# A change to a kernel

A Trainium2 kernel in Tile. Each change is traced through the code before it is run; then its result is given, and at the end why.

## The inputs

From the reference program:

~~~python
D_MODEL = 1024
BATCH = 1
SEQ = 128
DEPTH = 2
DEC_BATCH = 1
DEC_SEQ = 256
PAST_LEN = 128
GRID_W = 64
N_HEADS = 8
QK_NOPE = 64
QK_ROPE = 32
V_HEAD = 64
Q_LORA = 384
KV_LORA = 256
AXIS_ROPE = QK_ROPE // 2
ROPE_THETA = 10000.0
Q_BLOCK = 128
W_CONF = D_MODEL // 4
CONF_K = 31
W_SC = D_MODEL // 4
SC_K = 3
W_FN = D_MODEL // 4
FN_GROUPS = 4
FN_GROUP_W = W_FN // FN_GROUPS
N_BRANCH = 4
FF_HIDDEN = ((8 * D_MODEL // 3 + 255) // 256) * 256
EPS = 1e-6
OFF_QA = 0
OFF_KVA = OFF_QA + Q_LORA
OFF_CONF = OFF_KVA + KV_LORA + QK_ROPE
OFF_SC = OFF_CONF + 2 * W_CONF
OFF_FN = OFF_SC + 3 * W_SC
OFF_GATE = OFF_FN + W_FN
IN_COLS = OFF_GATE + N_BRANCH * D_MODEL
kernel_name = 'hybrid_mla_conv_fourier_diffusion_step'
_drawn_inputs = setup_inputs
def setup_inputs(seed: int = 0) -> dict:
    key = jax.random.key(seed)
    ks = iter(jax.random.split(key, 40))
    def nrm(shape, scale):
        return jax.random.normal(next(ks), shape, jnp.float32) * scale
    def gain(shape):
        return 1.0 + nrm(shape, 0.02)
    d = D_MODEL
    return {
        'x_prompt': nrm((BATCH, SEQ, d), 1.0),
        'x_sample': nrm((DEC_BATCH, DEC_SEQ, d), 1.0),
        'cache_ckv': nrm((DEC_BATCH, DEPTH, PAST_LEN, KV_LORA), 1.0),
        'cache_krope': nrm((DEC_BATCH, DEPTH, PAST_LEN, QK_ROPE), 1.0),
        'c': nrm((DEC_BATCH, d), 1.0),
        'c_ctx': nrm((d,), 1.0),
        'w_ada': nrm((DEPTH, d, 6 * d), 0.5 * d ** -0.5),
        'b_ada': nrm((DEPTH, 6 * d), 0.01),
        'g_norm1': gain((DEPTH, d)),
        'g_norm2': gain((DEPTH, d)),
        'w_in': nrm((DEPTH, d, IN_COLS), d ** -0.5),
        'g_qa': gain((DEPTH, Q_LORA)),
        'w_qb': nrm((DEPTH, Q_LORA, N_HEADS * (QK_NOPE + QK_ROPE)), Q_LORA ** -0.5),
        'g_kva': gain((DEPTH, KV_LORA)),
        'w_kvb': nrm((DEPTH, KV_LORA, N_HEADS * (QK_NOPE + V_HEAD)), KV_LORA ** -0.5),
        'w_o_mla': nrm((DEPTH, N_HEADS * V_HEAD, d), (N_HEADS * V_HEAD) ** -0.5),
        'w_conf_dw': nrm((DEPTH, CONF_K, W_CONF), CONF_K ** -0.5),
        'b_conf_dw': nrm((DEPTH, W_CONF), 0.01),
        'g_conf_ln': gain((DEPTH, W_CONF)),
        'b_conf_ln': nrm((DEPTH, W_CONF), 0.01),
        'w_conf_pw': nrm((DEPTH, W_CONF, d), W_CONF ** -0.5),
        'w_sc_conv': nrm((DEPTH, SC_K, W_SC), SC_K ** -0.5),
        'w_sc_out': nrm((DEPTH, W_SC, d), W_SC ** -0.5),
        'w_fn': nrm((DEPTH, W_FN, d), W_FN ** -0.5),
        'w_out': nrm((DEPTH, d, d), d ** -0.5),
        'w_ffn_gate': nrm((DEPTH, d, FF_HIDDEN), d ** -0.5),
        'w_ffn_up': nrm((DEPTH, d, FF_HIDDEN), d ** -0.5),
        'w_ffn_down': nrm((DEPTH, FF_HIDDEN, d), FF_HIDDEN ** -0.5),
        'g_final': gain((d,)),
    }
def setup_inputs(seed=0):
    import zlib
    import numpy as np
    out = dict(_drawn_inputs(seed))
    spreads = {}
    factors = {'cache_ckv': 5.12,
     'cache_krope': 8.0,
     'b_ada': 3.076,
     'g_norm1': 2.845,
     'g_norm2': 6.742,
     'g_qa': 8.0,
     'g_kva': 7.691,
     'b_conf_dw': 23.988,
     'g_conf_ln': 53.297,
     'b_conf_ln': 182.823,
     'g_final': 20.052}
    for name, (base, spread) in spreads.items():
        noise = np.random.default_rng([zlib.crc32(name.encode()), seed]).standard_normal(out[name].shape)
        drawn = base * np.exp(spread * noise) if base else spread * noise
        out[name] = __import__('jax').numpy.asarray(drawn.astype(out[name].dtype))
    for name, factor in factors.items():
        out[name] = (out[name] * factor).astype(out[name].dtype)
    return out
~~~

## The kernel

This version passes the check below. Parts that the changes do not touch are left out, as marked.

~~~python
from collections import deque
from contextlib import ExitStack
import numpy as np
import concourse.bass as bass
import concourse.tile as tile
from concourse import mybir
from concourse._compat import with_exitstack
from concourse.masks import make_identity
F32 = mybir.dt.float32
F32R = mybir.dt.float32r
AF = mybir.ActivationFunctionType
ALU = mybir.AluOpType
AX = mybir.AxisListType
D = 1024
DEPTH = 2
TP = 128
TS = 256
TT = TP + TS
NH = 8
FF = 2816
EPS = 1e-6
THIRDS = ((0, 7), (7, 14), (14, 22))
ADA_GAP, ADA_RUN = 2, 4
PE_MODS = ((0, 2), (0, 4))
ROWS = ((((0, 3), (0, 5)), 0, -23, 0.62), (((1, 1), (1, 0), (1, 4), (1, 3)), 0, 18, 0.75),
        (((1, 2), (1, 5)), 1, -23, 0.62))
ROW_PAUSE = (-2, 15)
ROW_COST = 1.2
FIRST_PREP = ("p1 w p2", "p3 s0 s1", "w s2 s3", "s4", "p6 w p7 s5", "s6 s7")
FN_ADA = (0, 2, 2, 0, 1, 1, 2, 0)
N_RAW = 7
N_SPLIT = 4
AHEAD = 2
GATE_BUDGET = 2.2
BRANCHES = ((3, "w_fn", 2, 1), (2, "w_sc_out", 2, 0), (0, "w_o_mla", 4, 5), (1, "w_conf_pw", 2, 2))
QB = (("r", (0, 1, 2, 3)), ("n", (0, 1)), ("n", (2, 3)), ("r", (4, 5, 6, 7)), ("n", (4, 5)), ("n", (6, 7)))
N_R = 30
N_F = 18
C_P, C_S, C_FOLD = 256, 386, 902
KR_COLS = 640 + np.arange(32)
PP = slice(0, TP)
SS = slice(TP, TT)
def _rope_perm():
    d = np.arange(32)
    return np.where(d % 16 < 8, d + 8, d - 8)
def _first_cols():
    tiles = [t * 128 + np.arange(128) for t in range(5)]
    tiles.append(np.concatenate([KR_COLS, KR_COLS, KR_COLS, KR_COLS[_rope_perm()]]))
    return tiles + [1952 + t * 128 + np.arange(128) for t in range(2)]
# ... lines 50 to 52 left out
    def win(c0):
        return c0 + ar
    def tile8(tag, w, cols):
        for k in range(8):
            out.append((tag, w, l, k, cols))
    def k_outer(tag, tiles):
        for k in range(6):
            for w, cols in tiles:
                out.append((tag, w, l, k, cols))
        for w, cols in tiles:
            for k in (6, 7):
                out.append((tag, w, l, k, cols))
    k_outer("ko", [("w_in", cols) for cols in _first_cols()[:5]])
    for tag, c0, tiles in (("fn", 1952, (0, 1)), ("conf", 672, (2, 3))):
# ... lines 67 to 144 left out
class _Slots:
    def __init__(self, pool, n, shape, dt, name):
        self.free = deque(pool.tile(shape, dt, name=f"{name}{i}") for i in range(n))
    def get(self):
        return self.free.popleft()
    def put(self, *ts):
        self.free.extend(ts)
class _Stream:
    def __init__(self, nc, ws, plan, raw_p, split_p, on_ada, before_chunk, mid_chunk):
        self.nc, self.ws, self.items = nc, ws, plan
        self.raw_p, self.split_p = raw_p, split_p
# ... lines 156 to 161 left out
        self.raw = {}
# ... lines 163 to 168 left out
    def _width(self, i):
        it = self.items[i]
        return 128 * len(it[1]) if it[0] == "m" else 1024
    def _first_unread(self):
        i = self.pos
        limit = self.mains[self.n_split] if self.n_split < len(self.mains) else len(self.items)
        while i < len(self.items) and self.items[i][0] == "m" and i < limit:
            i += 1
        return i
    def load(self):
        top = min(self._first_unread() + N_RAW, len(self.items))
        while self.n_dma < top:
            i = self.n_dma
            n = self._width(i)
            t = self.raw_p.tile([128, 1024], F32, name="raw")
# ... lines 184 to 190 left out
    def _hi(self):
        i = self.mains[self.n_split]
        self.load()
        r = self.raw[i]
        hi = self.split_p.tile([128, 1024], F32R, name="whi")
        n = slice(0, self._width(i))
        self.nc.scalar.copy(hi[:, n], r[:, n])
        self.halves[i] = [hi]
    def _split(self, parts=1):
        i = self.mains[self.n_split]
        if i not in self.halves:
            self._hi()
        hi, r, w = self.halves[i][0], self.raw.pop(i), self._width(i)
        lo = self.split_p.tile([128, 1024], F32R, name="wlo")
        for n in (slice(j * w // parts, (j + 1) * w // parts) for j in range(parts)):
            self.nc.vector.tensor_tensor(out=lo[:, n], in0=r[:, n], in1=hi[:, n].bitcast(F32), op=ALU.subtract)
        self.halves[i].append(lo)
        self.n_split += 1
    def split_next(self, parts=1):
        self.load()
        self._split(parts)
    def split_first(self):
        r = self.raw.pop(self.mains[0])
        hi, lo = (self.split_p.tile([128, 1024], F32R, name=n) for n in ("whi", "wlo"))
        self.halves[self.mains[0]] = [hi, lo]
        self.n_split = 1
        for n in (slice(0, 512), slice(512, 1024)):
            self.nc.scalar.copy(hi[:, n], r[:, n])
            yield
            self.nc.vector.tensor_tensor(out=lo[:, n], in0=r[:, n], in1=hi[:, n].bitcast(F32), op=ALU.subtract)
            yield
    def used(self):
        if self.b >= 4 and not self.mid_done:
            self.mid_done = True
            self.mid_chunk()
        if self.m < 7 or self.n_split == len(self.mains):
            return
        i = self.mains[self.n_split]
        self.load()
        if i in self.raw and self.issued[i] < self.m - 1 and i not in self.halves and self.n_split < self.m + AHEAD + 1:
            self._hi()
    def adas(self, most=99):
        while most and self.pos < len(self.items) and self.items[self.pos][0] != "m":
            most -= 1
            self.load()
            self.on_ada(self.items[self.pos], self.raw.pop(self.pos))
            self.pos += 1
# ... lines 238 to 256 left out
    def block(self, tag, width=1):
        if self.b == self.end:
            self.chunk()
        b = self.b
        assert self.blocks[b][0] == tag, (self.blocks[b][:4], tag)
        self.b += width
        return tuple(t[:, b * 128:(b + width) * 128] for t in self.cur)
class _Tasks:
    def __init__(self):
        self.q = deque()
        self.turn = 0
        self.last = 0
    def add(self, fn, cost=1.0, delay=1, name=None):
        self.q.append((fn, cost, delay, name))
    def first(self, fn, cost=1.0):
        self.q.appendleft((fn, cost, 0, None))
    def run(self, budget):
        self.turn += 1
        fresh = budget >= 0
        while self.q and self.turn >= self.last + self.q[0][2] and (fresh or self.q[0][1] <= budget):
            fn, cost, _, _ = self.q.popleft()
            fn()
            budget -= cost
            fresh = False
            self.last = self.turn
        return budget
    def until(self, name):
        while any(t[3] == name for t in self.q):
            self.q.popleft()[0]()
        self.last = self.turn
@with_exitstack
def kernel_body(ctx: ExitStack, tc: tile.TileContext, ws, xin, vec, cv, cc, kr, wkr, tab_d, dft_d,
# ... lines 289 to 292 left out
    const = ctx.enter_context(tc.tile_pool(name="const", bufs=1))
    raw_p = ctx.enter_context(tc.tile_pool(name="raw_p", bufs=N_RAW))
    split_p = ctx.enter_context(tc.tile_pool(name="split_p", bufs=N_SPLIT))
    act_p = ctx.enter_context(tc.tile_pool(name="act_p", bufs=1))
    soft_p = ctx.enter_context(tc.tile_pool(name="soft_p", bufs=2))
    small = ctx.enter_context(tc.tile_pool(name="small", bufs=8))
    ps_acc = ctx.enter_context(tc.tile_pool(name="ps_acc", bufs=3, space=bass.MemoryType.PSUM))
    ps_s = ctx.enter_context(tc.tile_pool(name="ps_s", bufs=2, space=bass.MemoryType.PSUM))
    ps_t = ctx.enter_context(tc.tile_pool(name="ps_t", bufs=2, space=bass.MemoryType.PSUM))
    ps_a = ctx.enter_context(tc.tile_pool(name="ps_a", bufs=1, space=bass.MemoryType.PSUM))
    F = _Slots(act_p, N_F, [128, 400], F32, "f")
    R = _Slots(act_p, N_R, [128, 386], F32R, "r")
    x = const.tile([128, 8, TT], F32, name="x")
    vecs = const.tile([128, vec.shape[1]], F32, name="vecs")
    tab = const.tile([128, 2, TS], F32, name="tab")
    dft = const.tile([128, C_FOLD + 128], F32, name="dft")
    kr_w = const.tile([128, 8, 32], F32, name="kr_w")
    ident = const.tile([128, 128], F32, name="ident")
    ones = {n: const.tile([128, 128], F32, name=f"ones{n}") for n in (1024, 256)}
    ones_r = {n: const.tile([128, 128], F32R, name=f"onesr{n}") for n in (1024, 256)}
    fold_r = const.tile([128, 128], F32R, name="fold_r")
    eps, eps_h = (const.tile([128, 1], F32, name=n) for n in ("eps", "eps_h"))
    silu_c = const.tile([128, 8, 32], F32, name="silu_c")
    c_tmp = const.tile([128, 2, 8, 2], F32, name="c_tmp")
    mod = const.tile([128, DEPTH, 6, 8, 2], F32, name="mod")
    bias0 = const.tile([128, 8, 2], F32, name="bias0")
    gqa_s = const.tile([128, DEPTH, 3], F32, name="gqa_s")
    dw_h = const.tile([128, DEPTH, 2, 31], F32, name="dw_h")
    ln_h = const.tile([128, 2, DEPTH, 2], F32, name="ln_h")
    kT = const.tile([128, NH, 512], F32, name="kT")
    v_sb = const.tile([128, 4, 512], F32, name="v_sb")
    c_row = kT[:, 0:4, :].rearrange("p a b -> p (a b)")
    junk = kT[:, 4:8, :].rearrange("p a b -> p (a b)")
    cpad = [const.tile([128, 429], F32, name=f"cpad{i}") for i in range(2)]
    spad = [const.tile([128, 387], F32, name=f"spad{i}") for i in range(2)]
    def vv(name, *shape):
        o, n = V0[name]
        a = vecs[:, o:o + n]
        if len(shape) == 2:
            return a.rearrange("p (a b) -> p a b", a=shape[0])
        if len(shape) == 3:
            return a.rearrange("p (a b c) -> p a b c", a=shape[0], b=shape[1])
        return a
# ... lines 336 to 345 left out
    c_in = vv("c", 8, 2)
    dve, act, pe, pool = nc.vector, nc.scalar, nc.tensor, nc.gpsimd
    AT = slice(0, TT)
    HALVES = ((PP, 0), (SS, 1))
    def mm(out, lhsT, rhs, start=True, stop=True):
        pe.matmul(out, lhsT=lhsT, rhs=rhs, start=start, stop=stop)
    def mm3(out, w, m, start, stop, n=AT):
        mm(out, w[0], m[0][:, n], start, False)
        mm(out, w[0], m[1][:, n], False, False)
        mm(out, w[1], m[0][:, n], False, stop)
    def tt(out, a, b, op):
        dve.tensor_tensor(out=out, in0=a, in1=b, op=op)
    def ts(out, a, s, op):
        dve.tensor_scalar(out=out, in0=a, scalar1=s, scalar2=None, op0=op)
    def stt(out, a, s, b, op0, op1):
        dve.scalar_tensor_tensor(out=out, in0=a, scalar=s, in1=b, op0=op0, op1=op1)
    def actf(out, a, func, **k):
        act.activation(out=out, in_=a, func=func, **k)
    def tables(name):
        act.preload_act_table_set(name)
    def new_acc():
        return ps_acc.tile([128, 512], F32, name="acc")
    def new_s():
        return ps_s.tile([128, 512], F32, name="sps")
    def new_t():
        return ps_t.tile([128, 512], F32, name="tps")
    def sub_hi(src, hi, lo, n=AT):
        tt(lo[:, n], src, hi[:, n].bitcast(F32), ALU.subtract)
    def split(src, n=AT):
        hi, lo = R.get(), R.get()
        act.copy(hi[:, n], src)
        sub_hi(src, hi, lo, n)
        return hi, lo
    held = []
    def hold(*fns):
        old, held[:] = list(held), fns
        for fn in old:
            fn()
    def split_hi(src, n=AT):
        hi, lo = R.get(), R.get()
        act.copy(hi[:, n], src)
        return (hi, lo), lambda: sub_hi(src, hi, lo, n)
    urgent, tasks, slow, fourier = (_Tasks() for _ in range(4))
    budget = [2.0]
    attn_at, attn_slot = {}, [0]
    ada_ps = [None]
    sh_pad = [None]
    def on_ada(item, raw):
        k = item[-1]
        if item[0] == "d":
            on_row(item, raw)
            return
        if k == 0:
            ada_ps[0] = ps_a.tile([128, 512], F32, name="adaps")
        ps = ada_ps[0]
        if item[0] == "h":
            for e in range(2):
                for j in range(4):
                    mm(ps[32 * j:32 * j + 32, 0:128], silu_c[:, 2 * k + e, :],
                       raw[:, 512 * e + 128 * j:512 * e + 128 * j + 128], k + e == 0, 2 * k + e == 7)
            if k == 3:
                urgent.add(lambda: ada_end(item, ps), 0.5, 0)
            return
        n = 256
        lhsT = sh_pad[0][:, 32 * k:32 * k + 32] if item[0] == "b" else silu_c[:, k, :]
        for j in range(4):
            mm(ps[32 * j:32 * j + 32, 0:n], lhsT, raw[:, n * j:n * j + n], k == 0, k == 7)
        if k == 7:
            if item[0] == "b":
                F.put(sh_pad[0])
            urgent.add(lambda: ada_end(item, ps), 0.5, 0)
    rows_ready = []
    n_rows = [0]
    def c_rows():
        rows_ready.clear()
        nc.sync.dma_start(out=c_row, in_=cv[:, :].rearrange("r d -> (r d)").partition_broadcast(128))
    def c_rows_tanh():
        actf(junk, c_row, AF.Tanh, scale=0.5)
    def c_rows_silu(r):
        z = c_row[:, r * D:(r + 1) * D]
        stt(z, junk[:, r * D:(r + 1) * D], 1.0, z, ALU.add, ALU.mult)
        rows_ready.append(r)
    def on_row(item, raw):
        _, l, p, t = item
        assert len(rows_ready) == 2
        n_rows[0] += 1
        for r in range(2):
            dve.scalar_tensor_tensor(out=junk[:, 0:D], in0=raw, scalar=0.5, in1=c_row[:, r * D:(r + 1) * D],
                                     op0=ALU.mult, op1=ALU.mult, accum_out=mod[:, l, p, t, r:r + 1])
        if t == 7:
            m = mod[:, l, p]
            tt(m, m, b_ada[:, l, p, :, None].to_broadcast([128, 8, 2]), ALU.add)
            mod_end(l, p, m)
    def mod_end(l, p, m, t=slice(0, 8)):
        if p in (1, 4):
            g = g_norm[1 if p == 1 else 2][:, l, t, None].to_broadcast([128, t.stop - t.start, 2])
            stt(m, m, 1.0, g, ALU.add, ALU.mult)
        elif p == 2:
            ts(m, m, 0.5, ALU.mult)
# ... lines 445 to 460 left out
        _, l, p, _ = item
# ... lines 462 to 464 left out
           b_ada[:, l, p, :, None].to_broadcast([128, 8, 2]), ALU.add)
        mod_end(l, p, m)
    def pad_shift(m):
        t = F.get()
        sh_pad[0] = t
        pool.memset(t[:, 0:256], 0.0)
        pool.tensor_copy(t[:, 0:256].rearrange("p (k c) -> p k c", c=32)[:, :, 0:2], m)
    def before_chunk():
        urgent.run(9.0)
        for fn in attn_at.get((attn_slot[0], "pe"), ()):
            fn()
    def mid_chunk():
        fourier.run(0.0)
        for fn in attn_at.get((attn_slot[0], "use"), ()):
            fn()
        attn_slot[0] += 1
        left = tasks.run(budget[0])
        if budget[0] >= 0:
            left -= ROW_COST * n_rows[0]
        n_rows[0] = 0
        slow.run(max(left, 0.0) if budget[0] >= 0 else -1.0)
    st = _Stream(nc, ws, plan, raw_p, split_p, on_ada, before_chunk, mid_chunk)
    def proj(tag, hs, out):
        n = len(hs)
        for k in range(n):
            mm3(out, st.block(tag), hs[k], k == 0, k == n - 1)
            st.used()
    def add_sq(src, acc):
        sq = F.get()
        actf(sq[:, AT], src, AF.Square)
        if acc is None:
            return sq
        tt(acc[:, AT], acc[:, AT], sq[:, AT], ALU.add)
        F.put(sq)
        return acc
    def halves(acc, scale=1.0):
        hi, lo = R.get(), R.get()
        actf(hi[:, AT], acc[:, AT], AF.Copy, scale=scale)
        if scale == 1.0:
            sub_hi(acc[:, AT], hi, lo)
        else:
            stt(lo[:, AT], acc[:, AT], scale, hi[:, AT].bitcast(F32), ALU.mult, ALU.subtract)
        F.put(acc)
        return hi, lo
    def mm2(out, w, m, n=AT):
        mm(out, w, m[0][:, n], True, False)
        mm(out, w, m[1][:, n], False, True)
    def rstd_a(m, n, ps):
        mm2(ps[:, AT], ones_r[n], m)
        R.put(*m)
        y, a = F.get(), F.get()
        actf(a[:, AT], ps[:, AT], AF.Ln, bias=eps[:, 0:1])
        actf(y[:, AT], a[:, AT], AF.Exp, scale=-0.5)
        return y, a, ps
    def rstd_b(s):
        y, a, ps = s
        tt(a[:, AT], y[:, AT], y[:, AT], ALU.mult)
        stt(a[:, AT], ps[:, AT], EPS, a[:, AT], ALU.add, ALU.mult)
        dve.tensor_scalar(out=a[:, AT], in0=a[:, AT], scalar1=-0.5, scalar2=1.5, op0=ALU.mult, op1=ALU.add)
        tt(y[:, AT], y[:, AT], a[:, AT], ALU.mult)
        F.put(a)
        return y
    norm = {}
    tail = []
    def mods(l, which):
        return (mod[:, l, 1], mod[:, l, 0]) if which == 1 else (mod[:, l, 4], mod[:, l, 3])
    def scale_x(o, src, dst, A):
        for n, j in HALVES:
            ts(dst[:, n], src[:, n], A[:, o, j:j + 1], ALU.mult)
    def x_done(o, l, which):
# ... lines 535 to 541 left out
        A, B = mods(l, which)
# ... lines 543 to 554 left out
        def add():
            if o == 0:
                norm["ss"] = sq
            else:
                tt(norm["ss"][:, AT], norm["ss"][:, AT], sq[:, AT], ALU.add)
                F.put(sq)
# ... lines 561 to 564 left out
    def h_hi(k, B):
        hi = R.get()
        for n, j in HALVES:
            actf(hi[:, n], norm["xa", k][:, n], AF.Identity, bias=B[:, k, j:j + 1])
        return hi, R.get()
    def h_lo(k, B, hi, lo):
        t = norm.pop(("xa", k))
        for n, j in HALVES:
            stt(lo[:, n], t[:, n], B[:, k, j:j + 1], hi[:, n].bitcast(F32), ALU.add, ALU.subtract)
        F.put(t)
    def make_h(k, B):
        both = h_hi(k, B)
        h_lo(k, B, *both)
        return both
    def finish(i, rstd, eng):
        t = norm["xa", i]
        eng.tensor_tensor(out=t[:, AT], in0=t[:, AT], in1=rstd[:, AT], op=ALU.mult)
    def rope_products(g, ps, w2):
        for j in range(4):
            mm(ps[32 * j:32 * j + 32, w2], kr_w[:, 4 * g + j, :], norm["xa", 4 * g + j][:, w2], g == 0, g == 1)
    def outer_psum():
        return [new_acc() for _ in range(3)] + [new_s() for _ in range(2)] + [new_t()]
    def k_outer(l, which, evac):
        ps = outer_psum()
        w2 = slice(0, TT + 2)
        B = mods(l, which)[1]
        h = []
        n_t = 6 if which == 2 else 5
        for k in range(6):
            for t in range(n_t):
                mm3(ps[t][:, w2], st.block("ko"), norm["xs", k], k == 0, False, w2)
                st.used()
                if (k, t) == (1, 3):
                    state = rstd_a(norm.pop("ss"), 1024, new_t())
                elif (k, t) == (2, 0):
                    rstd = rstd_b(state)
# ... lines 601 to 621 left out
    def first_outer(lat, fn):
        ps = outer_psum()
        A, B = mods(0, 1)
        w0 = []
        def first_products(t):
            m = norm["xs", 0]
            w0.append(st.block("ko"))
            mm(ps[t][:, AT], w0[t][0], m[0][:, AT], True, False)
            if t == 4:
                for i in range(5):
                    mm(ps[i][:, AT], w0[i][0], m[1][:, AT], False, False)
                for i in range(5):
                    mm(ps[i][:, AT], w0[i][1], m[0][:, AT], False, False)
        def raw(ps):
            u = F.get()
            act.copy(u[:, AT], ps[:, AT])
            return u
        for k in range(6):
            for t in range(5):
# ... lines 641 to 647 left out
                if (k, t) == (3, 2):
                    st.adas()
                    urgent.run(9.0)
                    prep(4)
                    prep(5)
# ... lines 653 to 668 left out
        ps = [new_acc() for _ in range(2)]
        h = []
        for k in range(8):
            xs = norm.pop(("xs", k))
            for t in range(2):
                mm3(ps[t][:, AT], st.block("fn"), xs, k == 0, k == 7)
                st.used()
            R.put(*xs)
            st.adas(FN_ADA[k])
            if k == 0:
                rstd = rstd_b(rstd_a(norm.pop("ss"), 1024, new_t()))
            elif k == 2:
                urgent.run(9.0)
                for i in range(4, 8):
                    finish(i, rstd, pool)
# ... lines 684 to 691 left out
        for t in range(2):
            fn.append(raw(ps[t]))
        yield h
        urgent.run(9.0)
        h.extend([make_h(i, B) for i in (4, 5)])
        yield
        h.extend([make_h(i, B) for i in (6, 7)])
        pad_shift(B)
        for u in [lat[t] for t in range(5)] + fn:
            pool.tensor_tensor(out=u[:, AT], in0=u[:, AT], in1=rstd[:, AT], op=ALU.mult)
        F.put(rstd)
        yield
    def bias_of(ps):
        b = small.tile([128, 2], F32, name="bias")
        dve.tensor_copy(b, ps[:, TT:TT + 2])
        return b
    ctx_in = {}
    def load_ctx(l):
        rows_ready.clear()
        nc.sync.dma_start(out=kT[64:96, :, TP:2 * TP], in_=kr[l][:, None, :].to_broadcast([32, NH, TP]))
        ctx_in[l] = F.get()
        nc.sync.dma_start(out=ctx_in[l][:, 0:256], in_=cc[l])
    def start():
        act.dma_start(out=vecs, in_=vec)
        def load_x(a, b):
            for k in range(a, b):
                nc.sync.dma_start(out=x[:, k, :], in_=xin[:, k, :])
        def consts():
            load_ctx(0)
            nc.sync.dma_start(out=tab, in_=tab_d)
            nc.sync.dma_start(out=dft, in_=dft_d)
        for i, a, b in ((4, 0, 2), (5, 2, 4), (8, 4, 5), (11, 5, 8)):
            st.extra[i] = lambda a=a, b=b: load_x(a, b)
        st.extra[14] = lambda: nc.sync.dma_start(out=kr_w, in_=wkr[0])
        st.extra[30] = consts
        st.load()
# ... lines 728 to 744 left out
        ts(ln_h[:, 1], b_ln, 0.5, ALU.mult)
        warm_ps = new_t()
        warm(warm_ps, 8)
        for _ in range(4):
# ... lines 749 to 752 left out
        next(w)
        urgent.run(9.0)
        prep(0)
        for _ in w:
            pass
    def first_prep(k):
        for fn in FIRST_PREP[k].split():
            if fn == "w":
                st.split_next()
            else:
                (prep if fn[0] == "p" else square)(int(fn[1]))
    def warm(ps, n):
        for _ in range(n):
            mm(ps[:, 0:128], ones[1024], ones[1024])
    def prep(o):
        A = mod[:, 0, 1]
        hi, lo = norm["xs", o] = R.get(), R.get()
        for n, j in HALVES:
            actf(hi[:, n], x[:, o, n], AF.Copy, scale=A[:, o, j:j + 1])
        for n, j in HALVES:
            stt(lo[:, n], x[:, o, n], A[:, o, j:j + 1], hi[:, n].bitcast(F32), ALU.mult, ALU.subtract)
    def square(o):
        sq = F.get()
        actf(sq[:, AT], x[:, o, :], AF.Square)
        if o == 0:
            norm["ss"] = sq
        else:
            acc = norm["ss"]
            pool.tensor_tensor(out=acc[:, AT], in0=acc[:, AT], in1=sq[:, AT], op=ALU.add)
            F.put(sq)
    def mixers(l):
# ... lines 784 to 788 left out
        def add_bias(u, b):
            for n, j in HALVES:
                ts(u[:, n], u[:, n], b[:, j:j + 1], ALU.add)
        def evac_first(t, ps, rstd):
            u = F.get()
            lat[t] = u
            if t == 5:
                act.copy(u[:, 0:TT + 2], ps[:, 0:TT + 2])
                return
            tt(u[:, AT], ps[:, AT], rstd[:, AT], ALU.mult)
            lat_b.append(bias_of(ps))
        fn = []
        if l:
            h = k_outer(l, 1, evac_first)
        else:
            more_h = first_outer(lat, fn)
            h = next(more_h)
        nrm = {}
        qn, ckv_s, ckv_pc = [], [], []
        def lat_sq():
            n = slice(0, TT + 2 if l else TT)
            if l == 0:
                act.copy(fold_r, dft[:, C_FOLD:C_FOLD + 128])
            nrm["k"] = split(lat[5][:, n], n)
            for key, ks in (("q", (0, 1, 2)), ("c", (3, 4))):
                for k in ks:
                    sq = F.get()
                    for n, j in HALVES:
                        actf(sq[:, n], lat[k][:, n], AF.Square, bias=lat_b[k][:, j:j + 1])
                    if key in nrm:
                        tt(nrm[key][:, AT], nrm[key][:, AT], sq[:, AT], ALU.add)
                        F.put(sq)
                    else:
                        nrm[key] = sq
            nrm["q"] = halves(nrm["q"], 256.0 / 384.0)
            nrm["c"] = halves(nrm["c"])
        d_f, d_in = [], []
        four = {}
        def four1(t):
            if t:
                ps = four["ps"]
                for i in range(2):
                    a = F.get()
                    act.copy(a[:, 0:256], ps[:, 256 * i:256 * i + 256])
                    four[t - 1, i] = a
            if t < 3:
                ps = new_s()
                for i in range(2):
                    mm(ps[:, 256 * i:256 * i + 256], fn[i][:, t * 128:(t + 1) * 128], dft[:, 0:256])
                four["ps"] = ps
            else:
                F.put(*fn)
        def four2(i):
            ps = new_s()
            a = four[0, i]
            mm(ps[:, 0:65], a[:, 0:128], dft[:, C_P:C_P + 65])
            mm(ps[:, 65:130], a[:, 128:256], dft[:, C_P + 65:C_P + 130])
            for e in range(2):
                for t in range(2):
                    c = C_S + 129 * (2 * e + t)
                    mm(ps[:, 130 + 129 * e:259 + 129 * e], four[1 + t, i][:, 128 * e:128 * e + 128],
                       dft[:, c:c + 129], t == 0, t == 1)
            F.put(*(four[t, i] for t in range(3)))
            four["ps"] = ps
        def four3():
            t, u = F.get(), F.get()
            act.copy(u[:, 0:388], four["ps"][:, 0:388])
            for o, p, n in ((0, 0, 64), (TP, 130, 128)):
                even, odd = u[:, p:p + n + 1], u[:, p + n + 1:p + 2 * n + 2]
                tt(t[:, o:o + n + 1], even, odd, ALU.subtract)
                tt(t[:, o + n + 1:o + 2 * n], even[:, n - 1:0:-1], odd[:, n - 1:0:-1], ALU.add)
            F.put(u)
            d_f.append(t)
        def d_split(i):
            d_in.append(split(d_f[i][:, AT]))
            F.put(d_f[i])
        def four_tasks():
            for t in range(4):
                fourier.add(lambda t=t: four1(t), 0.0)
            fourier.add(lambda: four2(0), 0.0)
            fourier.add(four3, 0.0)
            fourier.add(lambda: four2(1), 0.0, 0)
            fourier.add(four3, 0.0)
        def lat_bias():
            for t in range(5):
                add_bias(lat[t], lat_b[t])
            if l == 0:
                for t in range(2):
                    add_bias(fn[t], bias0[:, 6 + t])
                four_tasks()
        def key_fold():
            u = lat[5]
            n = TT + 2 if l else TT
            ps = new_s()
            mm2(ps[:, 0:n], fold_r, nrm["k"], slice(0, n))
            R.put(*nrm.pop("k"))
            b = bias_of(ps) if l else lat_b[5]
            for n, j in HALVES:
                actf(u[:, n], ps[:, n], AF.Identity, bias=b[:, j:j + 1])
        def lat_rstd_a():
            tables("natural_log_exp_and_others")
            nrm["q"] = rstd_a(nrm["q"], 256, new_t())
            nrm["c"] = rstd_a(nrm["c"], 256, new_t())
        def lat_rstd_b():
            for key in "qc":
                nrm[key] = rstd_b(nrm[key])
        def lat_scale():
            for k in range(5):
                u = lat[k]
                g, r = (gqa_s[:, l, k:k + 1], nrm["q"]) if k < 3 else (g_kva[:, l, k - 3:k - 2], nrm["c"])
                stt(u[:, AT], u[:, AT], g, r[:, AT], ALU.mult, ALU.mult)
# ... lines 900 to 902 left out
            for k in range(3):
                hi = R.get()
                act.copy(hi[:, AT], lat[k][:, AT])
                qn.append((hi, R.get()))
            for k in range(2):
                u = lat[3 + k]
                hi, lo = R.get(), R.get()
                act.copy(hi[:, 0:TS], u[:, SS])
                ckv_s.append((hi, lo))
                hi, lo = R.get(), R.get()
                act.copy(hi[:, 0:TP], u[:, PP])
                act.copy(hi[:, TP:2 * TP], ctx_in[l][:, k * TP:(k + 1) * TP])
                ckv_pc.append((hi, lo))
        def lat_lo():
            for k in range(3):
                sub_hi(lat[k][:, AT], *qn[k])
            for k in range(2):
                u = lat[3 + k]
                sub_hi(u[:, SS], *ckv_s[k], slice(0, TS))
                sub_hi(u[:, PP], *ckv_pc[k], slice(0, TP))
                sub_hi(ctx_in[l][:, k * TP:(k + 1) * TP], *ckv_pc[k], slice(TP, 2 * TP))
            F.put(ctx_in[l], *(lat[k] for k in range(5)))
        def key_rope():
            u = lat[5]
            act.copy(kT[64:96, 0, PP], u[64:96, PP])
            rt = F.get()
            tt(rt[64:96, SS], u[96:128, SS], tab[96:128, 1, :], ALU.mult)
            tt(kT[64:96, 0, 256:512], u[64:96, SS], tab[64:96, 0, :], ALU.mult)
            tt(kT[64:96, 0, 256:512], kT[64:96, 0, 256:512], rt[64:96, SS], ALU.add)
            F.put(u, rt)
            pool.dma_start(out=out_kr[l], in_=kT[64:96, 0, PP])
        def key_rope_all():
            act.copy(kT[64:96, 1:NH, PP], kT[64:96, 0:1, PP].to_broadcast([32, NH - 1, TP]))
            act.copy(kT[64:96, 1:NH, 256:512], kT[64:96, 0:1, 256:512].to_broadcast([32, NH - 1, TS]))
        def lat_tasks():
            tasks.add(lat_sq, 1.5)
            tasks.add(lat_rstd_a, 0.0, 2)
            tasks.add(lat_bias, 1.0, 0)
            tasks.add(key_fold, 0.0, 0)
            tasks.add(lat_rstd_b, 3.3)
            tasks.add(lat_scale, 2.4, 0)
            tasks.add(lat_lo, 2.8)
            tasks.add(key_rope, 1.1, 1)
            tasks.add(key_rope_all, 0.0, 1, "lat")
        if l:
            lat_tasks()
        if l:
            pair = [new_acc() for _ in range(2)]
            for k in range(8):
                for ps in pair:
                    mm3(ps[:, AT], st.block("fn"), h[k], k == 0, k == 7)
                    st.used()
            for ps in pair:
                u = F.get()
                act.copy(u[:, AT], ps[:, AT])
                fn.append(u)
            four_tasks()
        th = []
        pair = [new_acc() for _ in range(2)]
        for k in range(8):
            for ps in pair:
                mm3(ps[:, AT], st.block("conf"), h[k], k == 0, k == 7)
                st.used()
            if l == 0 and k in (0, 1):
                next(more_h)
            if k == 5:
                tables("exp_and_others")
        for ps in pair:
            t = F.get()
            actf(t[:, AT], ps[:, AT], AF.Tanh, scale=0.5)
            th.append(t)
        co = []
        for i in range(2):
            ps = new_acc()
            proj("conf", h, ps[:, AT])
            stt(cpad[i][:, 15:143], th[i][:, PP], 1.0, ps[:, PP], ALU.add, ALU.mult)
            stt(cpad[i][:, 158:414], th[i][:, SS], 1.0, ps[:, SS], ALU.add, ALU.mult)
            F.put(th[i])
        def tap(i, j):
            if j == 0:
                co.append(F.get())
            o = co[i]
            if j == 0:
                dve.tensor_scalar(out=o[:, 0:399], in0=cpad[i][:, 0:399], scalar1=dw_h[:, l, i, 0:1],
                                  scalar2=b_dw[:, l, i:i + 1], op0=ALU.mult, op1=ALU.add)
            else:
                stt(o[:, 0:399], cpad[i][:, j:j + 399], dw_h[:, l, i, j:j + 1], o[:, 0:399],
                    ALU.mult, ALU.add)
# ... lines 991 to 995 left out
        for i in range(2):
            ps = new_acc()
            proj("sc", h, ps[:, AT])
            g = F.get()
            act.copy(g[:, AT], ps[:, AT])
            ps = new_acc()
            proj("sc", h, ps[:, AT])
# ... lines 1003 to 1005 left out
            proj("sc", h, ps[:, AT])
            act.copy(g[:, AT], ps[:, AT])
            gb.append(g)
        def sc_conv(i):
            s = F.get()
            ts(s[:, 0:385], spad[i][:, 0:385], w_sc[:, l, i, 0:1], ALU.mult)
            for j in (1, 2):
                stt(s[:, 0:385], spad[i][:, j:j + 385], w_sc[:, l, i, j:j + 1], s[:, 0:385],
                    ALU.mult, ALU.add)
            g = gb[i]
            tt(g[:, PP], g[:, PP], s[:, 0:128], ALU.mult)
            tt(g[:, SS], g[:, SS], s[:, 129:385], ALU.mult)
            F.put(s)
        def sc_split(i):
            c_in2.append(split(gb[i][:, AT]))
            F.put(gb[i])
        for i in range(2):
            tasks.add(lambda i=i: sc_conv(i), 1.9, 0)
        for j in range(31):
            for i in range(2):
                slow.add(lambda i=i, j=j: tap(i, j), 0.55, 0)
        b_in = []
        ln = {}
        def ln_mean():
            ln["ps"] = ps = new_acc()
            for n, c in ((PP, 0), (SS, 143)):
                for i in range(2):
                    mm(ps[:, n], ones[256], co[i][:, c:c + n.stop - n.start], i == 0, i == 1)
        def ln_center():
            ps = ln["ps"]
            for i in range(2):
                z = F.get()
                tt(z[:, PP], co[i][:, 0:128], ps[:, PP], ALU.subtract)
                tt(z[:, SS], co[i][:, 143:399], ps[:, SS], ALU.subtract)
                F.put(co[i])
                ln[i] = z
        def ln_sq():
            for i in range(2):
                ln["ss"] = add_sq(ln[i][:, AT], ln.get("ss"))
            ln["ss"] = halves(ln["ss"])
        def ln_rstd_a():
            tables("natural_log_exp_and_others")
            ln["r"] = rstd_a(ln["ss"], 256, new_acc())
            tables("exp_and_others")
        def ln_rstd_b():
            r = rstd_b(ln["r"])
            for i in range(2):
                tt(ln[i][:, AT], ln[i][:, AT], r[:, AT], ALU.mult)
            F.put(r)
            for i in range(2):
                z = ln[i]
                actf(z[:, AT], z[:, AT], AF.Identity, scale=ln_h[:, 0, l, i:i + 1],
                     bias=ln_h[:, 1, l, i:i + 1])
                t = F.get()
                actf(t[:, AT], z[:, AT], AF.Tanh)
                ln["t", i] = t
        def ln_silu():
            for i in range(2):
                z, t = ln[i], ln["t", i]
                stt(z[:, AT], t[:, AT], 1.0, z[:, AT], ALU.add, ALU.mult)
                F.put(t)
                b_in.append(split(z[:, AT]))
                F.put(z)
        tasks.until("lat")
        budget[0] = -1.0
        qT = [None] * NH
        turned_q = []
        def q_rope():
            for q, hds in turned_q:
                for i, hd in enumerate(hds):
                    if qT[hd] is None:
                        qT[hd] = F.get()
                    src = q[32 * i:32 * i + 32, AT]
                    (pool.tensor_copy if i % 2 else act.copy)(qT[hd][64:96, AT], src)
                F.put(q)
            turned_q.clear()
        for kind, hds in QB:
            ps = new_acc()
            proj("qb", qn, ps[:, AT])
            if kind == "n":
                for e, copy in ((0, act.copy), (1, dve.tensor_copy)):
                    if qT[hds[e]] is None:
                        qT[hds[e]] = F.get()
                    copy(qT[hds[e]][0:64, AT], ps[64 * e:64 * e + 64, AT])
                q_rope()
                continue
            q, sw = F.get(), F.get()
            act.copy(q[:, PP], ps[:, PP])
            dve.stream_shuffle(sw[:, SS], ps[:, SS], [int(i) for i in _rope_perm()])
            tt(q[:, SS], ps[:, SS], tab[:, 0, :], ALU.mult)
# ... lines 1096 to 1101 left out
        for p in range(4):
# ... lines 1103 to 1107 left out
            st.used()
            act.copy(kT[0:64, 2 * p, :], ps[0:64, :])
            dve.tensor_copy(kT[0:64, 2 * p + 1, :], ps[64:128, :])
        heads = {}
        o_in = [None] * 4
        def scores(hd):
            q = qT[hd]
            ps = [new_s() for _ in range(2)]
            for b in range(2):
                mm(ps[b][:, AT], q[0:96, 128 + 128 * b:256 + 128 * b], kT[0:96, hd, 128:512])
            mm(ps[0][:, TT:512], q[0:96, PP], kT[0:96, hd, PP])
            heads[hd] = ps
        def parts(ps):
            return ((ps[0][:, AT], 0, 384), (ps[1][:, AT], 384, 768), (ps[0][:, TT:512], 768, 896))
        def exps(hd):
            ps = heads[hd]
            mx = small.tile([128, 3], F32, name="mx")
            sm = small.tile([128, 3], F32, name="sm")
            for j, (s, _, _) in enumerate(parts(ps)):
                dve.tensor_reduce(out=mx[:, j:j + 1], in_=s, axis=AX.X, op=ALU.max, negate=True)
            p = soft_p.tile([128, 896], F32, name="p")
            for j, (s, a, b) in enumerate(parts(ps)):
                actf(p[:, a:b], s, AF.Exp, bias=mx[:, j:j + 1], accum_out=sm[:, j:j + 1])
            heads[hd] = (p, sm, ps)
        def shares(hd):
            p, sm, ps = heads[hd]
            dve.reciprocal(out=sm, in_=sm)
            for j, (_, a, b) in enumerate(parts(ps)):
                actf(p[:, a:b], p[:, a:b], AF.Copy, scale=sm[:, j:j + 1])
            heads[hd] = [p, None, None]
        def turn(hd):
            p = heads[hd][0]
            ps = [new_t() for _ in range(2)]
            for j in range(2):
                cols = (256, 640, 768) if j else (0, 384, 128, 512)
                for i, c in enumerate(cols):
                    pe.transpose(ps[j][:, i * 128:(i + 1) * 128], p[:, c:c + 128], ident)
            heads[hd][2] = ps
        def turned(hd):
            pT = soft_p.tile([128, 896], F32, name="pT")
            for j in range(2):
                n = 384 if j else 512
                act.copy(pT[:, 512 * j:512 * j + n], heads[hd][2][j][:, 0:n])
            heads[hd][1] = pT
        def values(pr):
# ... lines 1153 to 1164 left out
        def valued(pr):
            o_in[pr] = split(o_in[pr][:, AT])
            F.put(qT[2 * pr], qT[2 * pr + 1])
        ps = [new_acc(), new_acc(), new_t(), new_t()]
# ... lines 1169 to 1180 left out
        attn_slot[0] = 0
        def at(slot, kind, fn, *a):
            attn_at.setdefault((slot, kind), []).append(lambda: fn(*a))
        for hd in range(NH):
# ... lines 1185 to 1211 left out
        def gate():
            ps = new_acc()
            proj("gate", h, ps[:, AT])
            t = F.get()
            actf(t[:, AT], ps[:, AT], AF.Tanh, scale=0.5)
            return t
        merged = []
        for (br, _, _, lag), name, src in zip(BRANCHES, "dcab", (d_in, c_in2, o_in, b_in)):
# ... lines 1220 to 1260 left out
    def x_update(o, ps, g):
        for n, j in HALVES:
            stt(x[:, o, n], ps[:, n], g[:, o, j:j + 1], x[:, o, n], ALU.mult, ALU.add)
# ... lines 1264 to 1266 left out
        def evac_gu(t, ps, rstd):
            b = bias_of(ps)
            u = F.get()
            tt(u[:, AT], ps[:, AT], rstd[:, AT], ALU.mult)
            first[t] = (u, b)
            if t % 2 == 0:
                for n, j in HALVES:
                    actf(u[:, n], u[:, n], AF.Silu, bias=b[:, j:j + 1])
        def first_mul(i):
            s, (u, b) = first[2 * i][0], first[2 * i + 1]
            for n, j in HALVES:
                stt(u[:, n], u[:, n], b[:, j:j + 1], s[:, n], ALU.add, ALU.mult)
            F.put(s)
        def first_split(i):
            u = first[2 * i + 1][0]
            hid[i] = split(u[:, AT])
            F.put(u)
# ... lines 1284 to 1335 left out
        def newton(n):
            tt(sq[:, n], y[:, n], y[:, n], ALU.mult)
            tt(v[:, n], v[:, n], sq[:, n], ALU.mult)
            stt(y[:, n], v[:, n], 1.5, y[:, n], ALU.add, ALU.mult)
        def write(eng, queue, a, b, n):
            xa = x[:, a:b, n]
            eng.tensor_tensor(out=xa, in0=xa, in1=y[:, None, n].to_broadcast(list(xa.shape)), op=ALU.mult)
            queue.dma_start(out=out_x[:, a:b, n], in_=xa)
# ... lines 1344 to 1356 left out
def _vec_layout():
    sizes = [("c", 16), ("b_ada", DEPTH * 48), ("g_norm1", DEPTH * 8), ("g_norm2", DEPTH * 8),
             ("g_qa", DEPTH * 3), ("g_kva", DEPTH * 2), ("w_conf_dw", DEPTH * 62), ("b_conf_dw", DEPTH * 2),
             ("g_conf_ln", DEPTH * 2), ("b_conf_ln", DEPTH * 2), ("w_sc_conv", DEPTH * 6), ("g_final", 8)]
    out, o = {}, 0
    for n, s in sizes:
        out[n] = (o, s)
        o += s
    return out
def _tables():
# ... lines 1367 to 1372 left out
    tab = np.tile(np.stack([np.cos(ang), sign * np.sin(ang)], axis=1), (4, 1, 1)).astype(np.float32)
    def cs(n):
        i = np.arange(n)
        a = 2 * np.pi * ((i[:, None] * i[None]) % n) / n
        return np.cos(a) / np.sqrt(n), np.sin(a) / np.sqrt(n)
# ... lines 1378 to 1380 left out
    fold = np.tile(np.eye(32), (4, 4))
    fold[:, 96:] = np.tile(np.eye(32)[:, _rope_perm()], (4, 1))
    c256, s256 = c256[:, :129], s256[:, :129]
    dft = np.concatenate([c64, s64, c128[:, :65], s128[:, :65], c256[:128], c256[128:], s256[:128], s256[128:],
                          fold], axis=1)
# ... lines 1386 to 1408 left out
    def feat(m):
        m = m.reshape(m.shape[:-1] + (m.shape[-1] // 128, 128))
        return np.moveaxis(m, -1, 0)
# ... lines 1412 to 1424 left out
    tab, dft = _tables()
    cv = np.ascontiguousarray(np.stack([a["c_ctx"], a["c"][0]]))
    return {"ws": ws, "xin": xin, "vec": vec, "cv": cv, "cc": cc, "kr": kr, "wkr": wkr, "tab": tab, "dft": dft}
_OUTS = [(128, 8, TT), (DEPTH, 128, 2, TP), (DEPTH, 32, TP)]
def kernel(**inputs):
# ... lines 1430 to 1434 left out
    for name, a in _layout(inputs).items():
        arrays[f"in_{name}"] = a
        args.append(nc.dram_tensor(f"in_{name}", a.shape, mybir.dt.from_np(a.dtype), kind="ExternalInput").ap())
    for i, shape in enumerate(_OUTS):
        args.append(nc.dram_tensor(f"out_{i}", shape, F32, kind="ExternalOutput").ap())
# ... lines 1440 to 1448 left out
~~~

## The check

Each version is built for the chip and then run in the instruction-level simulator with its race detector on. The run must end, and the outputs must be finite and agree with the reference within bounds. A version can fail by a data race, a semaphore race, a deadlock, NaN or inf, wrong values, a read of memory that it has not written, or a refusal by the build. The simulator fills memory that was never written with NaN and refuses most reads of bytes that still belong to an earlier tile. Tile gives a tile its slot at its first write; tiles of one tag take their slots in the order in which the code first writes them, while other ready work may be reordered; a deadlock over slots is found when the kernel is built.

## Change 1, to the kernel above

~~~diff
--- before.py
+++ after.py
@@ -824,20 +824,18 @@
             nrm["c"] = halves(nrm["c"])
         d_f, d_in = [], []
         four = {}
-        def four1(t):
-            if t:
-                ps = four["ps"]
-                for i in range(2):
-                    a = F.get()
-                    act.copy(a[:, 0:256], ps[:, 256 * i:256 * i + 256])
-                    four[t - 1, i] = a
-            if t < 3:
-                ps = new_s()
+        def four1():
+            four["ps"] = [new_s(), new_s(), new_t()]
+            for t, ps in enumerate(four["ps"]):
                 for i in range(2):
                     mm(ps[:, 256 * i:256 * i + 256], fn[i][:, t * 128:(t + 1) * 128], dft[:, 0:256])
-                four["ps"] = ps
-            else:
+        def four_copy(t):
+            if t == 0:
                 F.put(*fn)
+            for i in range(2):
+                a = F.get()
+                act.copy(a[:, 0:256], four["ps"][t][:, 256 * i:256 * i + 256])
+                four[t, i] = a
         def four2(i):
             ps = new_s()
             a = four[0, i]
@@ -849,10 +847,10 @@
                     mm(ps[:, 130 + 129 * e:259 + 129 * e], four[1 + t, i][:, 128 * e:128 * e + 128],
                        dft[:, c:c + 129], t == 0, t == 1)
             F.put(*(four[t, i] for t in range(3)))
-            four["ps"] = ps
-        def four3():
+            four["ps"][i] = ps
+        def four3(i):
             t, u = F.get(), F.get()
-            act.copy(u[:, 0:388], four["ps"][:, 0:388])
+            act.copy(u[:, 0:388], four["ps"][i][:, 0:388])
             for o, p, n in ((0, 0, 64), (TP, 130, 128)):
                 even, odd = u[:, p:p + n + 1], u[:, p + n + 1:p + 2 * n + 2]
                 tt(t[:, o:o + n + 1], even, odd, ALU.subtract)
@@ -863,12 +861,12 @@
             d_in.append(split(d_f[i][:, AT]))
             F.put(d_f[i])
         def four_tasks():
-            for t in range(4):
-                fourier.add(lambda t=t: four1(t), 0.0)
-            fourier.add(lambda: four2(0), 0.0)
-            fourier.add(four3, 0.0)
-            fourier.add(lambda: four2(1), 0.0, 0)
-            fourier.add(four3, 0.0)
+            fourier.add(four1, 0.0)
+            fourier.add(lambda: (four_copy(0), four_copy(1)), 0.0)
+            fourier.add(lambda: four_copy(2), 0.0)
+            fourier.add(lambda: (four2(0), four2(1)), 0.0)
+            for i in range(2):
+                fourier.add(lambda i=i: four3(i), 0.0)
         def lat_bias():
             for t in range(5):
                 add_bias(lat[t], lat_b[t])
~~~

### Trace

1. Hunks in order.
   - `four1()` now takes three PSUM tiles, `[new_s(), new_s(), new_t()]`, and issues all six matmuls.
   - `four_copy(t)` is new. At t == 0 it does `F.put(*fn)`; each call takes two F slots and copies one PSUM tile into them.
   - `four2(i)` stores its tile in `four["ps"][i]`, and `four3(i)` reads that entry.
   - `four_tasks` queues six tasks instead of eight. Tags touched: "sps" (2 bufs), "tps" (2 bufs) and the F slots.

2. How the tasks are spread. `mid_chunk` begins with `fourier.run(0.0)`. The first task runs because `fresh` is true. Every later task has delay 1, and `self.last = self.turn` stops the loop. So the mid chunks get: four1; copies 0 and 1; copy 2; four2 twice; four3(0); four3(1). That is six turns against seven before (the old `four2(1)` had delay 0 and shared a turn with the first `four3`).

3. Names and contents. The old code stored `four[t - 1, i]` for t = 1..3, so keys 0..2; the new code stores `four[t, i]` for t = 0..2. `four2` reads `four[0, i]`, `four[1, i]` and `four[2, i]`, all written by turn three and read at turn four. `four["ps"][i] = ps` overwrites entries 0 and 1 only after copies 0 and 1 have read them. `four3` reads columns 0:388; `four2` writes 0:65, 65:130, 130:259 and 259:388. Every byte is written under its name.

4. Accumulation bits. In each bank the two matmuls into 0:256 and 256:512 both use the default `start=True, stop=True`. The Trainium skill's PSUM page says a `first_mm` clears bits over the whole bank but not data. Neither half accumulates, so the second leaves the first half's numbers alone. In `four2`, the e = 0 pair finishes before e = 1 starts its own group, and the 65-column products are single matmuls.

5. Is `fn` recycled too early? `F.put(*fn)` comes a turn after the six matmuls that read it. A later user of that F slot writes the same tile, so Tile orders the write after those reads. Copies 1 and 2 read only PSUM.

6. F slots, as net change after each turn, with `fn` in the baseline.
   - Old: 0, +2, +4, +4 (peak +6), +1, -1 (peak +3), 0 (peak +1).
   - New: 0, +2, +4, -2, -1, 0.
   - In turn two the new code puts 2 before getting 4, so its peak is +2.
   - Only after turn six is the new count one higher than the old. In layer 1 the latents and context are released by about then; in layer 0 the projections may have reached `qT`: 8 qT, 2 co, 2 gb, 2 d_f, plus q and sw make 16 of 18. The popleft does not find an empty queue on the printed lines.

7. Does the third "tps" tile starve in layer 0? `lat_rstd_a` holds two `new_t` tiles, since `rstd_b` reads `ps` later. With budget 2.0, `lat_rstd_a` (0.0), `lat_bias` (1.0) and `key_fold` (0.0) run in one turn, and `lat_bias` queues the Fourier tasks. In the next mid chunk `four1` is traced first and its `new_t` matmul needs a slot of q or c; `lat_rstd_b` is traced just after. The DVE reads `stt(a..., ps...)` depend only on y, a and ps from the earlier turn, not on `four1`. The matmul waits for them and they do not wait for it. `key_fold` is already traced, so its "sps" tile has its readers. No cycle here.

8. Layer 1 is harder. `lat_tasks()` precedes the fn blocks and `four_tasks()` follows them. With eight blocks per `cur` tile and a mid chunk at `self.b >= 4`, taking chunks to be full (`chunk` is left out): the first fn mid runs `lat_sq`; the second runs nothing, because `lat_rstd_a` has delay 2; the first conf mid runs `four1` and then, in the same call, `lat_rstd_a`, `lat_bias`, `key_fold`.
   - "tps" order: four1's third, q, c. Two slots, so c waits.
   - "sps" order: four1's first and second, then key_fold. Two slots, so key_fold waits.

9. Does c wait for something that needs c? Either release serves. q's tile is released by `rstd_b` of q, traced at the second conf mid. That is DVE work on q's own y, a and ps, before c's in the loop `for key in "qc"`. The other tile is released by `four_copy(2)`, an ACT copy of finished matmuls. Neither has a data dependence on c. In strict program order on DVE, `bias_of(ps)` in key_fold would stand ahead of q's `stt`, and its matmul stands behind c's on PE; that would lock. But other ready work may be reordered, so q's `stt` can go ahead.

10. Does key_fold wait for something that needs key_fold? It needs copy 0 or copy 1, both traced at the second conf mid. Their sources are finished. Their destinations come from F: live are 6 lat, 1 context, 2 fn and 4 of y and a, so 13, leaving 5 older free slots; four are taken from the front, ahead of the returned `fn`. None of them is touched by key_fold or by c's rstd. The copies are ready on their own.

11. Could the table load pin ACT between them? `if k == 5: tables("exp_and_others")` stands in the conf loop. The second conf chunk covers k = 4..7, and its mid fires at the fourth block, the second `ps` of k = 5, inside `st.used()` and so before that `tables` call. Copies 0 and 1 and `lat_rstd_b` are traced before the load, so even a load that fences ACT does not separate key_fold from what frees its slot. Copy 2 comes after it, but c can use q's slot. If chunks were cut differently this margin would be thinner; `chunk` and `_layer_blocks` are left out.

12. The later PSUM pair. `four2(0)` and `four2(1)` hold both "sps" slots until `four3(0)` and `four3(1)`, one and two turns on. In layer 1 this falls in conf and sc, which show `new_acc`. In layer 0 it may reach the qb and kv projections; any `new_s` there waits for an ACT copy that needs only finished matmuls. Values and sums are the same as before.

13. Legality. ACT reads PSUM and writes SBUF, PE writes 256 fp32 columns inside one bank, and POOL is not involved. No bank is added: the pools still take 3 + 2 + 2 + 1 = 8.

14. Weighing. No wrong value, unwritten read or unordered access emerged. The riskiest new access is layer 1's three PSUM tiles taken just before `lat_rstd_a` and `key_fold`. It is closed by `rstd_b` of q and by the `four_copy` copies, which are ready without the waiting tiles. The forecast is a pass, with a slot deadlock at build as the main remaining risk.

Verdict before the run: it passes the check (chance of passing: 72 in 100).

### Result

The version deadlocked.

~~~text
DeadlockException: Deadlock detected!
Tile raw_6666 (needed by I-6667, InstDMACopy from kernel.py::185) is waiting for a slot of tag 'raw' (without tag= or offset=, a tile's tag is its name) of pool 'raw_p' (bufs=7); all of that tag's slots are held by raw_6321, raw_6368, raw_6410, raw_6467, raw_6516, raw_6565, raw_6599.
Tile tps_6630 (needed by I-6631, InstMatmult from kernel.py::351) is waiting for a slot of tag 'tps' (without tag= or offset=, a tile's tag is its name) of pool 'ps_t' (bufs=2); all of that tag's slots are held by tps_6617, tps_6625.
If the tiles on a line above must be live at the same time, raise bufs= for their tag or give some of them another tag.
  line 1438, in kernel: with _tile.TileContext(nc) as tc:
~~~

## Trying a fix

The message says that tps_6630 waits while tps_6617 and tps_6625 hold both 'tps' slots. Counting matches layer 1: `four1` makes 6617 and six matmuls, a table load follows, 6625 is q's tile, and two matmuls and two activations precede c's tile 6630. Releases come a mid chunk later: q's in `rstd_b`, the third's in `four_copy(2)`. Meanwhile `key_fold` queues matmuls, `bias_of` and ACT reads behind c; likely they bar DVE and ACT, so raw_6666 starves too. `key_fold` also wants an 'sps' slot that `four1` holds. The fault is the `new_t()` and two `new_s()` taken together by `four1` just ahead of `lat_rstd_a`. Both tags need `key_fold` traced first; queueing Fourier in `lat_bias` for both layers supplies that, whereas another pool for one tile leaves 'sps' exposed.

~~~diff
--- before.py
+++ after.py
@@ -874,5 +874,5 @@
                 for t in range(2):
                     add_bias(fn[t], bias0[:, 6 + t])
-                four_tasks()
+            four_tasks()
         def key_fold():
             u = lat[5]
@@ -955,5 +955,4 @@
                 act.copy(u[:, AT], ps[:, AT])
                 fn.append(u)
-            four_tasks()
         th = []
         pair = [new_acc() for _ in range(2)]
~~~

In layer 1 `four1` now comes one mid chunk after `key_fold`, as in layer 0. Its third tile waits for q's slot, whose `rstd_b` readers need nothing from `four1`; both 'sps' slots then have readers already traced. The Fourier work ends one turn later, likely still within sc, and F use stays near 13 of 18. The risks are left-out chunk bounds and a later PSUM wait that this fault hid; neither looks likely. Chance of passing: 77 in 100.

The patched version passed the check.

The pass confirms that queueing the Fourier tasks from `lat_bias` in both layers lets both tags drain; it was not run on a chip. It does not show which engine was barred, and the forecast rested on left-out chunk bounds. The patch cures the fault for the check, with all six matmuls still in one turn. It gives up starting `four1` in the same mid chunk as `lat_rstd_a` in layer 1. The diff is one move of the `four_tasks()` call. One sentence of the try needs correcting. `four_copy(2)` is traced two mid chunks after `four1`, not one. For 'tps' the patch works because `four1` now follows both `lat_rstd_a` and `key_fold`; 'sps' needs `key_fold` ahead of it too.

## Why change 1 failed

The rule, from the message: 'tps' has two slots, and a third tile waits for a release. Here both releases are traced in later mid chunks. On DVE, q's `rstd_b` comes after key_fold's `bias_of(ps)`, whose matmul comes after c's on PE; on ACT, `four_copy(2)` comes after c's Ln. Kept in traced order, each waits on the other. The message does not say why neither moved ahead.

The kernel before change 1 took no 'tps' tile in `four1` and one 'sps' tile per turn, so q and c had the two 'tps' slots to themselves.

On a chip. The build stops while the instructions are being ordered, so no program exists and nothing reaches a chip.

The trace in hindsight. Step 9 went wrong. It had step 8's order, four1's third, q, c over two slots, and wrote of strict program order "that would lock", then closed it with "other ready work may be reordered, so q's `stt` can go ahead". That takes a permission for a guarantee. Step 10 ("ready on their own") and step 11's "c can use q's slot" rest on the same assumption.

The printed code showed the risk: `fourier.run(0.0)` stands before `tasks.run(budget[0])`, `lat_rstd_b` is a task with delay 1, and `bias_of(ps)` lies between on DVE. No step followed the weight stream meanwhile, where `N_RAW` is 7 and loads continue before the next mid chunk. Step 14 names the right place but closes it by the same claim.

Step 8's "tps" order is confirmed by the ids. Its "sps" order is not tested by the message, which lists no 'sps' tile; the patched version removes both waits at once. Step 2's turns recount correctly.

To carry over. When a change takes an extra tile of a two-slot tag ahead of two existing users whose releases are traced later, walk each engine in traced order; if that walk locks, do not count on reordering to open it.
